# A change to a kernel

A Trainium2 kernel in Tile for eight cores. Each change is traced through the code before it is run; then its result is given, and at the end why.

## The reference

~~~python
import jax, jax.numpy as jnp
from jax import lax
import numpy as np
D_MODEL = 1024
BATCH = 1
SEQ = 1024
DEPTH = 1
HEAD_DIM = 64
SB_HEADS = 8
SB_WIDTH = SB_HEADS * HEAD_DIM
CONV_GROUPS = 4
CONV_WIDTH_CH = CONV_GROUPS * HEAD_DIM
MEM_HEADS = 4
MEM_WIDTH = MEM_HEADS * HEAD_DIM
MIX_WIDTH = SB_WIDTH + CONV_WIDTH_CH + MEM_WIDTH
N_MEM = 256
CONV_K = 3
SB_BLOCK = 128
EPS = 1e-6
SPLIT_POINTS = [
    SB_WIDTH,
    2 * SB_WIDTH,
    3 * SB_WIDTH,
    3 * SB_WIDTH + CONV_WIDTH_CH,
    3 * SB_WIDTH + 2 * CONV_WIDTH_CH,
    3 * SB_WIDTH + 3 * CONV_WIDTH_CH,
    3 * SB_WIDTH + 3 * CONV_WIDTH_CH + MEM_WIDTH,
]
PROJ_WIDTH = 3 * SB_WIDTH + 3 * CONV_WIDTH_CH + MEM_WIDTH + MIX_WIDTH
kernel_name = "hymba_sbattn_shortconv_memxattn"
def _rmsnorm(x, g):
    xf = x.astype(jnp.float32)
    y = xf * lax.rsqrt(jnp.mean(xf * xf, axis=-1, keepdims=True) + EPS)
    return (y * g.astype(jnp.float32)).astype(x.dtype)
def _stick_breaking_attention(q, k, v):
    b, t, h, dh = q.shape
    nblk = t // SB_BLOCK
    scale = dh ** -0.5
    key_pos = jnp.arange(t)
    q_blocks = q.reshape(b, nblk, SB_BLOCK, h, dh).transpose(1, 0, 2, 3, 4)
    starts = jnp.arange(nblk) * SB_BLOCK
    def block(args):
        q_blk, start = args
        q_pos = start + jnp.arange(SB_BLOCK)
        z = jnp.einsum('bqhd,bkhd->bhqk', q_blk, k,
                       preferred_element_type=jnp.float32) * scale
        before = key_pos[None, :] < q_pos[:, None]
        log_not = jnp.where(before, jax.nn.log_sigmoid(-z), 0.0)
        suffix = lax.cumsum(log_not, axis=3, reverse=True) - log_not
        w = jnp.where(before, jnp.exp(jax.nn.log_sigmoid(z) + suffix), 0.0)
        return jnp.einsum('bhqk,bkhd->bqhd', w.astype(v.dtype), v)
    out = lax.map(block, (q_blocks, starts))
    return out.transpose(1, 0, 2, 3, 4).reshape(b, t, h, dh)
def _causal_depthwise_conv(u, w, bias):
    c = u.shape[-1]
    y = lax.conv_general_dilated(
        u, w[:, None, :].astype(u.dtype), window_strides=(1,),
        padding=[(CONV_K - 1, 0)], dimension_numbers=('NWC', 'WIO', 'NWC'),
        feature_group_count=c)
    return y + bias.astype(u.dtype)
def _memory_attention(q, mk, mv):
    s = jnp.einsum('bthd,bmhd->bhtm', q, mk,
                   preferred_element_type=jnp.float32) * (q.shape[-1] ** -0.5)
    p = jax.nn.softmax(s, axis=-1)
    return jnp.einsum('bhtm,bmhd->bthd', p.astype(mv.dtype), mv)
def setup_float32(seed: int = 0) -> dict:
    key = jax.random.key(0)
    ks = jax.random.split(key, 14)
    f32 = jnp.float32
    x = jax.random.normal(ks[0], (BATCH, SEQ, D_MODEL), f32)
    mem = jax.random.normal(ks[1], (BATCH, N_MEM, D_MODEL), f32)
    g_in = 1.0 + 0.02 * jax.random.normal(ks[2], (DEPTH, D_MODEL), f32)
    w_in = jax.random.normal(ks[3], (DEPTH, D_MODEL, PROJ_WIDTH), f32) * D_MODEL ** -0.5
    conv_w = jax.random.normal(ks[4], (DEPTH, CONV_K, CONV_WIDTH_CH), f32) * CONV_K ** -0.5
    conv_b = 0.01 * jax.random.normal(ks[5], (DEPTH, CONV_WIDTH_CH), f32)
    g_mem = 1.0 + 0.02 * jax.random.normal(ks[6], (DEPTH, D_MODEL), f32)
    w_mem_kv = jax.random.normal(ks[7], (DEPTH, D_MODEL, 2 * MEM_WIDTH), f32) * D_MODEL ** -0.5
    g_sb_out = 1.0 + 0.02 * jax.random.normal(ks[8], (DEPTH, SB_WIDTH), f32)
    g_conv_out = 1.0 + 0.02 * jax.random.normal(ks[9], (DEPTH, CONV_WIDTH_CH), f32)
    g_mem_out = 1.0 + 0.02 * jax.random.normal(ks[10], (DEPTH, MEM_WIDTH), f32)
    w_out = jax.random.normal(ks[11], (DEPTH, MIX_WIDTH, D_MODEL), f32) * MIX_WIDTH ** -0.5
    g_final = 1.0 + 0.02 * jax.random.normal(ks[12], (D_MODEL,), f32)
    return {"x": x, "mem": mem, "g_in": g_in, "w_in": w_in, "conv_w": conv_w,
            "conv_b": conv_b, "g_mem": g_mem, "w_mem_kv": w_mem_kv,
            "g_sb_out": g_sb_out, "g_conv_out": g_conv_out, "g_mem_out": g_mem_out,
            "w_out": w_out, "g_final": g_final}
def reference_float32(x, mem, g_in, w_in, conv_w, conv_b, g_mem, w_mem_kv,
              g_sb_out, g_conv_out, g_mem_out, w_out, g_final):
    b, t, _ = x.shape
    for l in range(DEPTH):
        h = _rmsnorm(x, g_in[l])
        proj = h @ w_in[l]
        q_sb, k_sb, v_sb, u_c, b_c, c_c, q_mem, gate = jnp.split(proj, SPLIT_POINTS, axis=-1)
        y_sb = _stick_breaking_attention(
            q_sb.reshape(b, t, SB_HEADS, HEAD_DIM),
            k_sb.reshape(b, t, SB_HEADS, HEAD_DIM),
            v_sb.reshape(b, t, SB_HEADS, HEAD_DIM)).reshape(b, t, SB_WIDTH)
        y_conv = b_c * _causal_depthwise_conv(c_c * u_c, conv_w[l], conv_b[l])
        m = _rmsnorm(mem, g_mem[l])
        mk, mv = jnp.split(m @ w_mem_kv[l], 2, axis=-1)
        nm = mem.shape[1]
        y_mem = _memory_attention(
            q_mem.reshape(b, t, MEM_HEADS, HEAD_DIM),
            mk.reshape(b, nm, MEM_HEADS, HEAD_DIM),
            mv.reshape(b, nm, MEM_HEADS, HEAD_DIM)).reshape(b, t, MEM_WIDTH)
        y = jnp.concatenate([_rmsnorm(y_sb, g_sb_out[l]),
                             _rmsnorm(y_conv, g_conv_out[l]),
                             _rmsnorm(y_mem, g_mem_out[l])], axis=-1)
        x = x + (y * jax.nn.silu(gate)) @ w_out[l]
    return _rmsnorm(x, g_final)
_first_inputs = setup_float32
def setup_float32(seed=0):
    import zlib
    import numpy as np
    out = dict(_first_inputs(seed))
    spreads = {}
    factors = {'g_in': 3.234,
     'conv_b': 64.0,
     'g_mem': 6.955,
     'g_sb_out': 33.684,
     'g_conv_out': 48.437,
     'g_mem_out': 44.203,
     'g_final': 8.356}
    for name, (base, spread) in spreads.items():
        noise = np.random.default_rng([zlib.crc32(name.encode()), seed]).standard_normal(out[name].shape)
        drawn = base * np.exp(spread * noise) if base else spread * noise
        out[name] = __import__('jax').numpy.asarray(drawn.astype(out[name].dtype))
    for name, factor in factors.items():
        out[name] = (out[name] * factor).astype(out[name].dtype)
    return out
_narrow_inputs = setup_float32
def setup_float32(seed=0):
    out = dict(_narrow_inputs(seed))
    wider = {'g_sb_out': 5.62, 'g_conv_out': 5.8, 'g_mem_out': 5.67, 'g_final': 3.26}
    for name, times in wider.items():
        mean = out[name].mean()
        out[name] = (mean + times * (out[name] - mean)).astype(out[name].dtype)
    return out
_drawn_inputs = setup_float32
def setup_float32(seed=0):
    import zlib
    import numpy as np
    out = dict(_drawn_inputs(seed))
    spreads = {}
    factors = {}
    for name, (base, spread) in spreads.items():
        noise = np.random.default_rng([zlib.crc32(name.encode()), seed]).standard_normal(out[name].shape)
        drawn = base * np.exp(spread * noise) if base else spread * noise
        out[name] = __import__('jax').numpy.asarray(drawn.astype(out[name].dtype))
    for name, factor in factors.items():
        out[name] = (out[name] * factor).astype(out[name].dtype)
    return out
def setup_inputs():
    return {k: jnp.asarray(v).astype(jnp.bfloat16) for k, v in setup_float32(0).items()}
def reference(**inputs):
    out = reference_float32(**{k: v.astype(jnp.float32) for k, v in inputs.items()})
    return jax.tree.map(lambda v: v.astype(jnp.bfloat16), out)
~~~

## The kernel

This version passes the check below. Parts that the changes do not touch are left out, as marked.

~~~python
from contextlib import ExitStack
import concourse.bass as bass
import concourse.tile as tile
from concourse import mybir
AF = mybir.ActivationFunctionType
ALU = mybir.AluOpType
AX = mybir.AxisListType
BF = mybir.dt.bfloat16
F32 = mybir.dt.float32
GROUPS = [list(range(8))]
EPS = 1e-6
ALL8 = ("core_a", "core_b", "hbm")
def input_shard_spec():
    return {
        "mem": (None, ALL8, None),
        "g_sb_out": (None, ALL8),
    }
def kernel(tc: tile.TileContext, ins: dict, outs: list) -> None:
    nc = tc.nc
    V, S, T, G, SP = nc.vector, nc.scalar, nc.tensor, nc.gpsimd, nc.sync
    x = ins["x"][0]
    w_in = ins["w_in"][0].rearrange("(k p) n -> p k n", p=128)
    w_kv = ins["w_mem_kv"][0].rearrange("(k p) n -> p k n", p=128)
# ... lines 24 to 30 stand in the diff
            return ps.tile(shape, dt, name=name, tag="A", bufs=7)
        row = lambda a: a.rearrange("(o n) -> o n", o=1)
        col = lambda a: a.rearrange("(p o) -> p o", o=1)
        def sb(shape, dt, name):
            return one.tile(shape, dt, name=name)
        xo, gT = sb([128, 1024], BF, "xo"), sb([128, 8], BF, "gT")
        mh, gM = sb([32, 1024], BF, "mh"), sb([32, 1024], BF, "gM")
        W, Wc, Wkv = sb([128, 8, 256], BF, "W"), sb([128, 8, 192], BF, "Wc"), sb([128, 8, 64], BF, "Wkv")
        WO, gfin, xr = sb([128, 8, 1024], BF, "WO"), sb([128, 1024], BF, "gfin"), sb([128, 1024], BF, "xr")
        gsb, vec = sb([64, 1], BF, "gsb"), sb([6, 256], BF, "vec")
        xT = [sb([128, 8, 8, 64], BF, f"xT{c}") for c in range(2)]
        Rb = sb([128, 2, 8, 64], F32, "Rb")
        memT = sb([128, 8, 8, 32], BF, "memT")
        CV, QM, GM = sb([128, 8, 2, 66], BF, "CV"), sb([32, 8, 2, 64], BF, "QM"), sb([128, 2, 2, 64], BF, "GM")
        MK, MV = sb([32, 8, 256], BF, "MK"), sb([128, 4, 8, 16], BF, "MV")
        AR = [sb([128, 4, 64], BF, f"AR{c}") for c in range(2)]
        ssr = [sb([128, 8], F32, f"ssr{c}") for c in range(2)]
        fin = [sb([64, 8, 1024], BF, f"fin{c}") for c in range(2)]
        RT = [slice(64 * c, 64 * c + 64) for c in range(2)]
        shared = [xT[0][:], xT[1][:], Rb[0:64], memT[:], CV[:], QM[:], GM[:], MK[:], MV[:], AR[0][:], ssr[0][RT[0], :],
                  AR[1][:], ssr[1][RT[1], :], fin[0][:], fin[1][:]]
        S.dma_start(out=gT[:], in_=ins["g_in"][0].rearrange("(k p) -> p k", p=128))
        S.dma_start(out=mh[:], in_=ins["mem"][0])
        pid = SP.partition_id()
        for c in range(2):
            SP.dma_start(out=xo[64 * c:64 * c + 64, :], in_=x[bass.ds(pid * 64 + 512 * c, 64), :])
        SP.dma_start(out=gM[:], in_=row(ins["g_mem"][0]).to_broadcast([32, 1024]))
        wload = lambda i, base: SP.dma_start(out=W[:, :, 64 * i:64 * i + 64], in_=w_in[:, :, bass.ds(pid * 64 + base, 64)])
# ... lines 59 to 62 left out
        S.activation(warm[:, 1:2], warm[:, 0:1], AF.Sigmoid)
        ident = sb([128, 128], BF, "ident")
        G.memset(ident[:], 0.0)
        G.affine_select(out=ident[:], in_=ident[:], compare_op=ALU.not_equal, fill=1.0, base=0,
                        pattern=[[-1, 128]], channel_multiplier=1)
        mhalf = sb([128, 4], F32, "mhalf")
        G.memset(mhalf[:], -0.5)
        msk = sb([128, 128], BF, "msk")
        G.memset(msk[:], 0.0)
        G.affine_select(out=msk[:], in_=msk[:], compare_op=ALU.is_gt, fill=-1e30, base=0,
                        pattern=[[-1, 128]], channel_multiplier=1)
        zeros = sb([128, 1024], BF, "zeros")
        V.memset(zeros[:], 0.0)
        ones = sb([128, 1], BF, "ones")
# ... lines 77 to 88 stand in the diff
            inc = 0
            for o, i, kw in parts:
                inc += cc.remote_dma_broadcast_einops(o, i, remote_sem=sem, **kw)
            cc.wait_inc(sem, inc, acquire=acquire)
        st, rs = sb([128, 2], F32, "st"), sb([128, 2], F32, "rs")
        junk = sb([128, 1024], BF, "junk")
        xTo = sb([128, 8, 2, 64], BF, "xTo")
        identf, ones64 = sb([128, 128], F32, "identf"), sb([128, 64], F32, "ones64")
        G.tensor_copy(identf[:], ident[:])
        G.memset(ones64[:], 1.0)
        S.activation(junk[:], xo[:], AF.Square, accum_out=st[:, 0:1])
        S.activation(junk[0:32, :], mh[:], AF.Square, accum_out=st[0:32, 1:2])
        pts = [ptile([128, 4, 2, 64], BF, f"pt{h}") for h in range(2)]
        for k in range(8):
            T.transpose(pts[k // 4][:, k % 4].rearrange("p a b -> p (a b)"), xo[:, k * 128:(k + 1) * 128], ident[:])
        def xev(c):
            for h in range(2):
                V.tensor_tensor(xTo[:, 4 * h:4 * h + 4, c, :], pts[h][:, :, c, :],
                                gT[:, 4 * h:4 * h + 4].unsqueeze(2).to_broadcast([128, 4, 64]), op=ALU.mult)
        xev(0)
        for i in (128, 192):
            V.tensor_copy(W[0:1, 0, i:i + 1], xTo[0:1, 7, 0, 63:64])
        wload(2, 1024)
        wload(3, 2560)
        SP.dma_start(out=gsb[:], in_=col(ins["g_sb_out"][0]))
        send([(xT[0][:], xTo[:, :, 0, :], dict(repeat="R p k f -> S p k R f"))], [xT[0][:]])
        rsqrt(rs[:, 0:1], st[:, 0:1], 1024)
        xev(1)
        D = sb([128, 128], F32, "D")
        rbo = sb([64, 2, 64], F32, "rbo")
        V.tensor_scalar(D[:], identf[:], rs[:, 0:1], None, op0=ALU.mult)
        prb = ptile([64, 2, 64], F32, "prb")
        T.matmul(prb[:].rearrange("p c f -> p (c f)"), lhsT=ones64[:], rhs=D[:], start=True, stop=True)
        S.copy(rbo[:], prb[:])
# ... lines 123 to 129 stand in the diff
        rsqrt(rs[0:32, 1:2], st[0:32, 1:2], 1024)
        V.scalar_tensor_tensor(mn[:], mh[:], rs[0:32, 1:2], gM[:], op0=ALU.mult, op1=ALU.mult)
        pm = ptile([128, 8, 32], BF, "pm")
        for k in range(8):
            T.transpose(pm[:, k, :], mn[:, k * 128:(k + 1) * 128], ident[0:32, 0:32])
        V.tensor_copy(memTo[:], pm[:])
# ... lines 136 to 147 stand in the diff
        for c in range(2):
            SP.dma_start(out=xr[64 * c:64 * c + 64, :], in_=x[bass.ds(pid * 64 + 512 * c, 64), :])
        for g, (j0, nj, base) in enumerate(((4, 2, 512), (6, 2, 768), (0, 4, 0))):
            for r in range(8):
                rows = 16 * nj
                SP.dma_start(out=WO[16 * r:16 * r + 16, j0:j0 + nj, :],
                             in_=w_out[base + rows * r:base + rows * r + rows, :].rearrange("(j p) n -> p j n", j=nj))
        SP.dma_start(out=gfin[:], in_=row(ins["g_final"]).to_broadcast([128, 1024]))
        qT, kT, vT = sb([64, 1024], BF, "qT"), sb([64, 1024], BF, "kT"), sb([64, 1024], BF, "vT")
        v, gate = sb([128, 8, 64], BF, "v"), sb([64, 1024], BF, "gate")
        A = [sb([64, 512], BF, f"A{c}") for c in range(2)]
        pss = ps.tile([128, 8], F32, name="pss", tag="Q", bufs=1)
        def proj(w, c, m=128):
            p = ptile([m, 512], F32, "pj")
            for k in range(8):
# ... lines 163 to 456 stand in the diff
~~~

## The check

Each version is built for the chip and then run in the instruction-level simulator with its race detector on. The run must end, and the outputs must be finite and agree with the reference within bounds. A version can fail by a data race, a semaphore race, a deadlock, NaN or inf, wrong values, a read of memory that it has not written, or a refusal by the build. The simulator fills memory that was never written with NaN and refuses most reads of bytes that still belong to an earlier tile. Tile gives a tile its slot at its first write; tiles of one tag take their slots in the order in which the code first writes them, while other ready work may be reordered; a deadlock over slots is found when the kernel is built.

## Change 1, to the kernel above

~~~diff
--- before.py
+++ after.py
@@ -24,7 +24,7 @@
     w_out = ins["w_out"][0]
     out = outs[0][0]
     with tc.sbuf_pool(name="one", bufs=1) as one, \
-         tc.sbuf_pool(name="work", bufs=3) as work, \
+         tc.sbuf_pool(name="work", bufs=4) as work, \
          tc.psum_pool(name="ps", bufs=3) as ps, \
          tc.manual_schedule(), ExitStack() as tc_collective:
         def ptile(shape, dt, name):
@@ -77,12 +77,12 @@
         V.memset(ones[:], 1.0)
         Pcv = sb([128, 1026], BF, "Pcv")
         V.memset(Pcv[:, 0:2], 0.0)
-        Ps = [sb([128, 1032], F32, f"P{i}") for i in range(3)]
+        Ps = [sb([128, 1032], F32, f"P{i}") for i in range(4)]
         def rsqrt(dst, ssum, n):
             b = dst.base_partition()
             V.tensor_scalar(dst, ssum, 1.0 / n, EPS, op0=ALU.mult, op1=ALU.add)
             G.tensor_tensor(dst, dst, mhalf[b:b + dst.shape[0], 0:dst.shape[1]], op=ALU.pow)
-        cc = tc_collective.enter_context(tc.collective(replica_groups=GROUPS, shared_outs=shared, sems=10))
+        cc = tc_collective.enter_context(tc.collective(replica_groups=GROUPS, shared_outs=shared, sems=14))
         sems = list(cc.sems)
         def send(parts, acquire):
             sem = sems.pop(0)
@@ -123,7 +123,7 @@
         send([(Rb[0:64], rbo[:], dict(repeat="R p c f -> S p c R f"))], [Rb[0:64]])
         send([(xT[1][:], xTo[:, :, 1, :], dict(repeat="R p k f -> S p k R f"))], [xT[1][:]])
         pw0 = ptile([128, 512], F32, "pw0")
-        for i in range(8):
+        for i in range(5):
             T.matmul(pw0[:], lhsT=ident[:], rhs=zeros[:, 0:512], start=True, stop=True)
         memTo = sb([128, 8, 32], BF, "memTo")
         mn = sb([32, 1024], BF, "mn")
@@ -136,12 +136,12 @@
         send([(memT[:], memTo[:], dict(repeat="R p k f -> S p k R f"))], [memT[:]])
         for t in (Wc, Wkv):
             V.tensor_copy(t[0:1, 0, 0:1], memTo[0:1, 7, 31:32])
-        for i, base in enumerate((1536, 1792, 2048, 3072)):
-            SP.dma_start(out=Wc[:, :, 32 * i:32 * i + 32], in_=w_in[:, :, bass.ds(pid * 32 + base, 32)])
         for i, base in enumerate((2304, 3328)):
             SP.dma_start(out=Wc[:, :, 128 + 32 * i:160 + 32 * i], in_=w_in[:, :, bass.ds(pid * 32 + base, 32)])
         for i in range(2):
             SP.dma_start(out=Wkv[:, :, 32 * i:32 * i + 32], in_=w_kv[:, :, bass.ds(pid * 32 + 256 * i, 32)])
+        for i, base in enumerate((1536, 1792, 2048, 3072)):
+            SP.dma_start(out=Wc[:, :, 32 * i:32 * i + 32], in_=w_in[:, :, bass.ds(pid * 32 + base, 32)])
         for i, name in enumerate(("g_conv_out", "g_mem_out", "conv_b")):
             SP.dma_start(out=vec[i:i + 1, :], in_=row(ins[name][0]))
         SP.dma_start(out=vec[3:6, :], in_=ins["conv_w"][0])
@@ -163,294 +163,336 @@
                 T.matmul(p[:], lhsT=w(k), rhs=xT[c][:, k, :, :].rearrange("p r f -> p (r f)"), start=(k == 0), stop=(k == 7))
             return p
         rbv = lambda c, r0, r1: Rb[r0:r1, c].rearrange("p r f -> p (r f)")
-        hold = {}
-        def qk_pe(c):
-            hold["qk"] = proj(lambda k: W[:, k, 0:128], c)
-        def qk_ev(c):
+        tasks = {}
+        U = {}
+        def task(name, eng, dur, needs, fn, acq=0, rel=0):
+            tasks[name] = (eng, dur, needs, fn, acq, rel)
+        arrive = {"xT0": 10.2, "Rb": 12.4, "xT1": 15.2, "memT": 16.6, "Wvg": 11.6, "Wq": 16.1, "Wkv": 18.5,
+                  "Wc": 20.3, "vec": 20.5, "WOc": 25.0, "WOm": 27.0, "WOs": 31.5}
+        lat = {}
+        def mm_proj(key, w, c):
+            def fn():
+                U[key] = proj(w, c)
+            return fn
+        task("rbcopy", "A", 0.95, ["Rb"], lambda: S.copy(Rb[64:128], Rb[0:64]))
+        for c in range(2):
             sl = slice(c * 512, c * 512 + 512)
-            p = hold["qk"]
-            V.tensor_tensor(kT[:, sl], p[64:128, :], rbv(c, 0, 64), op=ALU.mult)
-            V.tensor_tensor(qT[:, sl], p[0:64, :], rbv(c, 0, 64), op=ALU.mult)
-        def vg_pe(c):
-            hold["vg"] = proj(lambda k: W[:, k, 128:256], c)
-        def vg_ev(c):
-            sl = slice(c * 512, c * 512 + 512)
-            p = hold["vg"]
-            V.tensor_tensor(vT[:, sl], p[0:64, :], rbv(c, 0, 64), op=ALU.mult)
-            hold["g1"] = work.tile([64, 512], BF, name="g1")
-            V.tensor_tensor(hold["g1"][:], p[64:128, :], rbv(c, 0, 64), op=ALU.mult)
-            hold["sg"] = work.tile([64, 512], BF, name="sg")
-            S.activation(hold["sg"][:], hold["g1"][:], AF.Sigmoid)
-        def vt(c):
-            pv = ptile([128, 4, 64], BF, "pv")
-            for b in range(4):
-                T.transpose(pv[:, b, :], vT[:, c * 512 + b * 128:c * 512 + b * 128 + 128], ident[0:64, 0:64])
-            S.copy(v[:, 4 * c:4 * c + 4, :], pv[:])
-        def gate_ev(c):
-            V.scalar_tensor_tensor(gate[:, c * 512:c * 512 + 512], hold["g1"][:], gsb[:], hold["sg"][:], op0=ALU.mult, op1=ALU.mult)
-        order = [0, 1, 2, 3, 7, 6, 5, 4]
-        stt = {}
-        def chunks(i):
-            n = (order[i] + 1) * 128
-            return [(0, n)] if n <= 512 else [(512, n), (0, 512)]
-        def st_z(i):
-            qb = order[i]
+            task(f"qk{c}", "P", 2.1, [f"xT{c}"], mm_proj(f"qk{c}", lambda k: W[:, k, 0:128], c), 1)
+            task(f"vg{c}", "P", 2.1, [f"xT{c}", "Wvg"], mm_proj(f"vg{c}", lambda k: W[:, k, 128:256], c), 1)
+            def ev(dst, key, r0, c=c):
+                return lambda: V.tensor_tensor(dst, U[key][r0:r0 + 64, :], rbv(c, 0, 64), op=ALU.mult)
+            task(f"kT{c}", "D", 0.6, [f"qk{c}", "Rb"], ev(kT[:, sl], f"qk{c}", 64))
+            task(f"qT{c}", "D", 0.6, [f"kT{c}"], ev(qT[:, sl], f"qk{c}", 0), 0, 1)
+            task(f"vT{c}", "D", 0.6, [f"vg{c}", "Rb"], ev(vT[:, sl], f"vg{c}", 0))
+            g1 = sb([64, 512], BF, f"g1{c}")
+            sg = sb([64, 512], BF, f"sg{c}")
+            task(f"g1{c}", "D", 0.6, [f"vT{c}"], ev(g1[:], f"vg{c}", 64), 0, 1)
+            task(f"sg{c}", "A", 0.52, [f"g1{c}"], lambda g1=g1, sg=sg: S.activation(sg[:], g1[:], AF.Sigmoid))
+            task(f"gate{c}", "D", 0.66, [f"sg{c}"], lambda g1=g1, sg=sg, sl=sl: V.scalar_tensor_tensor(
+                gate[:, sl], g1[:], gsb[:], sg[:], op0=ALU.mult, op1=ALU.mult))
+            def vt(c=c):
+                pv = U["pv", c] = ptile([128, 4, 64], BF, "pv")
+                for b in range(4):
+                    T.transpose(pv[:, b, :], vT[:, c * 512 + b * 128:c * 512 + b * 128 + 128], ident[0:64, 0:64])
+            task(f"vt{c}", "P", 0.25, [f"vT{c}"], vt, 1)
+            task(f"v{c}", "A", 0.27, [f"vt{c}"], lambda c=c: S.copy(v[:, 4 * c:4 * c + 4, :], U["pv", c][:]), 0, 1)
+        sigmoids = ["sg0", "sg1"]
+        order = (0, 1, 2, 3, 7, 6, 5, 4)
+        for i, qb in enumerate(order):
+            reuse = [f"pv{order[i - 4]}"] if i >= 4 else []
+            n = (qb + 1) * 128
             qs = slice(qb * 128, qb * 128 + 128)
-            nb = work.tile([128, 1024], F32, name="nb")
-            stt[i] = dict(nb=nb, pw={}, n=(qb + 1) * 128)
-            for ci, (c0, c1) in enumerate(chunks(i)):
+            cq = qb // 4
+            chunks = [(0, n)] if n <= 512 else [(512, n), (0, 512)]
+            bt = {}
+            def alloc(bt=bt, i=i, n=n):
+                bt["nb"] = work.tile([128, 1024], F32, name="nb")
+                bt["w"] = work.tile([128, 1024], BF, name="w")
+                bt["wT"] = work.tile([128, 8, 128], BF, name="wT")
+                bt["P"] = Ps[i % 4]
+                V.memset(bt["P"][:, n:n + 1], 1.0)
+            for ci, (c0, c1) in enumerate(chunks):
                 m = c1 - c0
-                z = ptile([128, 512], F32, "z")
-                T.matmul(z[:, 0:m], lhsT=qT[:, qs], rhs=kT[:, c0:c1], start=True, stop=ci > 0)
-                if ci == 0:
-                    T.matmul(z[:, m - 128:m], lhsT=ident[:], rhs=msk[:], start=False, stop=True)
-                S.activation(nb[:, c0:c1], z[:, 0:m], AF.Sigmoid, scale=-0.125)
-        def st_scan(i):
-            n, nb, P = stt[i]["n"], stt[i]["nb"], Ps[i % 3]
-            w = work.tile([128, 1024], BF, name="w")
-            stt[i]["w"] = w
-            V.memset(P[:, n:n + 1], 1.0)
-            for c0, c1 in chunks(i):
-                V.tensor_tensor_scan(P[:, c0:c1][:, ::-1], nb[:, c0:c1][:, ::-1], zeros[:, 0:c1 - c0],
-                                     1.0 if c1 == n else P[:, c1:c1 + 1], op0=ALU.mult, op1=ALU.add)
-                G.tensor_tensor(w[:, c0:c1], P[:, c0 + 1:c1 + 1], P[:, c0:c1], op=ALU.subtract)
-        def st_t(i):
-            w = stt[i]["w"]
-            wT = work.tile([128, 8, 128], BF, name="wT")
-            stt[i]["wT"] = wT
-            for c0, c1 in chunks(i):
-                b0, b1 = c0 // 128, c1 // 128
-                pw = ptile([128, 4, 128], BF, "pw")
-                for b in range(b0, b1):
-                    T.transpose(pw[:, b - b0, :], w[:, b * 128:b * 128 + 128], ident[:])
-                S.copy(wT[:, b0:b1, :], pw[:, 0:b1 - b0, :])
-        def st_pv(i):
-            qb = order[i]
-            wT = stt[i]["wT"]
-            py = ptile([64, 128], F32, "py")
-            for b in range(qb, -1, -1):
-                T.matmul(py[:], lhsT=v[:, b, :], rhs=wT[:, b, :], start=(b == qb), stop=(b == 0))
-            y2 = work.tile([64, 128], BF, name="y2")
-            o = (qb % 4) * 128
-            V.tensor_tensor(A[qb // 4][:, o:o + 128], py[:], gate[:, qb * 128:qb * 128 + 128], op=ALU.mult)
-            S.activation(y2[:], py[:], AF.Square)
-            stt[i]["y2"] = y2
-        def st_ss(i):
-            T.matmul(pss[:, order[i]:order[i] + 1], lhsT=stt[i]["y2"][:], rhs=ones[0:64, :], start=True, stop=True)
+                def z(bt=bt, ci=ci, c0=c0, c1=c1, m=m, qs=qs, alloc=alloc):
+                    if ci == 0:
+                        alloc()
+                    p = bt["z", ci] = ptile([128, 512], F32, "z")
+                    T.matmul(p[:, 0:m], lhsT=qT[:, qs], rhs=kT[:, c0:c1], start=True, stop=ci > 0)
+                    if ci == 0:
+                        T.matmul(p[:, m - 128:m], lhsT=ident[:], rhs=msk[:], start=False, stop=True)
+                def nb(bt=bt, ci=ci, c0=c0, c1=c1, m=m):
+                    S.activation(bt["nb"][:, c0:c1], bt["z", ci][:, 0:m], AF.Sigmoid, scale=-0.125)
+                def scan(bt=bt, c0=c0, c1=c1, m=m, n=n):
+                    P = bt["P"]
+                    V.tensor_tensor_scan(P[:, c0:c1][:, ::-1], bt["nb"][:, c0:c1][:, ::-1], zeros[:, 0:m],
+                                         1.0 if c1 == n else P[:, c1:c1 + 1], op0=ALU.mult, op1=ALU.add)
+                def wd(bt=bt, c0=c0, c1=c1):
+                    P = bt["P"]
+                    G.tensor_tensor(bt["w"][:, c0:c1], P[:, c0 + 1:c1 + 1], P[:, c0:c1], op=ALU.subtract)
+                def tr(bt=bt, ci=ci, c0=c0, c1=c1):
+                    pw = bt["pw", ci] = ptile([128, 4, 128], BF, "pw")
+                    for b in range(c0 // 128, c1 // 128):
+                        T.transpose(pw[:, b - c0 // 128, :], bt["w"][:, b * 128:b * 128 + 128], ident[:])
+                def tev(bt=bt, ci=ci, c0=c0, c1=c1, m=m):
+                    S.copy(bt["wT"][:, c0 // 128:c1 // 128, :], bt["pw", ci][:, 0:m // 128, :])
+                k = f"{qb}.{ci}"
+                task("z" + k, "P", m * .00051 + (.29 if ci == 0 else .11), [f"qT{cq}", f"kT{c0 // 512}"] + reuse, z, 1)
+                task("nb" + k, "A", m * .00083 + .06, ["z" + k], nb, 0, 1)
+                sigmoids.append("nb" + k)
+                task("scan" + k, "D", m * .00213 + .06, ["nb" + k] + ([f"scan{qb}.0"] if ci else []), scan)
+                task("w" + k, "G", m * .0022 + .13, ["scan" + k], wd)
+                task("t" + k, "P", m * .00051 + .05, ["w" + k], tr, 1)
+                task("e" + k, "A", m * .00083 + .06, ["t" + k], tev, 0, 1)
+            def pv(bt=bt, qb=qb):
+                py = bt["py"] = ptile([64, 128], F32, "py")
+                for b in range(qb, -1, -1):
+                    T.matmul(py[:], lhsT=v[:, b, :], rhs=bt["wT"][:, b, :], start=(b == qb), stop=(b == 0))
+            def am(bt=bt, qb=qb, qs=qs):
+                o = (qb % 4) * 128
+                V.tensor_tensor(A[qb // 4][:, o:o + 128], bt["py"][:], gate[:, qs], op=ALU.mult)
+            def y2(bt=bt):
+                bt["y2"] = work.tile([64, 128], BF, name="y2")
+                S.activation(bt["y2"][:], bt["py"][:], AF.Square)
+            def ss(bt=bt, qb=qb):
+                T.matmul(pss[:, qb:qb + 1], lhsT=bt["y2"][:], rhs=ones[0:64, :], start=True, stop=True)
+            task(f"pv{qb}", "P", .066 * qb + .2, [f"e{qb}.{j}" for j in range(len(chunks))] + [f"v{j}" for j in range(cq + 1)], pv, 1)
+            task(f"A{qb}", "D", .2, [f"pv{qb}", f"gate{cq}"], am)
+            task(f"y2{qb}", "A", .16, [f"A{qb}"], y2, 0, 1)
+            task(f"ss{qb}", "P", .1, [f"y2{qb}"], ss)
         Pqm = sb([64, 1024], BF, "Pqm")
-        def cproj_pe(c):
-            hold["cp", c] = proj(lambda k: Wc[:, k, 0:128], c)
-        def cproj_ev(c):
-            V.tensor_tensor(Pcv[:, 2 + 512 * c:514 + 512 * c], hold["cp", c][:], rbv(c, 0, 128), op=ALU.mult)
-        def qproj_pe():
-            p = hold["qp"] = ptile([128, 512], F32, "pq")
+        a2a = dict(rearrange="R (j p) S f -> S (R p) j f", sizes={"p": 16})
+        def qproj():
+            p = U["qp"] = ptile([128, 512], F32, "pq")
             for k in range(8):
                 for c in range(2):
                     T.matmul(p[64 * c:64 * c + 64, :], lhsT=Wc[:, k, 128:192], rhs=xT[c][:, k, :, :].rearrange("p r f -> p (r f)"),
                              start=(k == 0), stop=(k == 7), tile_position=(0, 64 * c))
-        def qproj_ev():
-            for c in range(2):
-                V.tensor_tensor(Pqm[:, 512 * c:512 * c + 512], hold["qp"][64 * c:64 * c + 64, :], rbv(c, 0, 64), op=ALU.mult)
-        def cexchange():
-            parts = []
-            a2a = dict(rearrange="R (j p) S f -> S (R p) j f", sizes={"p": 16})
-            for c in range(2):
+        task("qproj", "P", 2.2, ["xT0", "xT1", "Wq"], qproj, 1)
+        for c in range(2):
+            task(f"qev{c}", "D", .6, ["qproj", "Rb"] + ([f"qev0"] if c else []), lambda c=c: V.tensor_tensor(
+                Pqm[:, 512 * c:512 * c + 512], U["qp"][64 * c:64 * c + 64, :], rbv(c, 0, 64), op=ALU.mult), 0, c)
+            task(f"cproj{c}", "P", 2.1, [f"xT{c}", "Wc"], mm_proj(f"cp{c}", lambda k: Wc[:, k, 0:128], c), 1)
+            task(f"cev{c}", "D", .6, [f"cproj{c}", "rbcopy"], lambda c=c: V.tensor_tensor(
+                Pcv[:, 2 + 512 * c:514 + 512 * c], U[f"cp{c}"][:], rbv(c, 0, 128), op=ALU.mult), 0, 1)
+            def csend(c=c):
                 a = Pcv[:, 512 * c:512 * c + 512].rearrange("p (s f) -> p s f", s=8)
                 ap = [list(t) for t in a.ap]
                 ap[-1][1] = 66
-                parts.append((CV[:, :, c, :], bass.AP(a.tensor, a.offset, ap), a2a))
+                send([(CV[:, :, c, :], bass.AP(a.tensor, a.offset, ap), a2a)], [CV[:, :, c, :]])
+            task(f"csend{c}", "G", .1, [f"cev{j}" for j in range(c + 1)], csend)
+            lat[f"csend{c}"] = 2.0
+        def qsend():
+            parts = []
             for c in range(2):
                 sl = slice(512 * c, 512 * c + 512)
                 parts.append((QM[:, :, c, :], Pqm[0:32, sl].rearrange("p (s f) -> p s f", s=8), dict(rearrange="R p S f -> S p R f")))
                 parts.append((GM[:, :, c, :], Pqm[32:64, sl].rearrange("p (s f) -> p s f", s=8), a2a))
-            send(parts, [CV[:], QM[:], GM[:]])
+            send(parts, [QM[:], GM[:]])
+        task("qsend", "G", .2, ["qev0", "qev1"], qsend)
+        lat["qsend"] = 2.0
         mko, mvo = sb([32, 256], BF, "mko"), sb([128, 4, 16], BF, "mvo")
-        def memkv_pe():
-            p = hold["mk"] = ptile([32, 256], F32, "pmk")
+        def mk_pe():
+            p = U["mk"] = ptile([32, 256], F32, "pmk")
             for k in range(8):
                 T.matmul(p[:], lhsT=Wkv[:, k, 0:32], rhs=memT[:, k, :, :].rearrange("p r f -> p (r f)"), start=(k == 0), stop=(k == 7))
-            p = hold["mv"] = ptile([128, 2, 32], F32, "pmv")
+        def mv_pe():
+            p = U["mv"] = ptile([128, 2, 32], F32, "pmv")
             for b in range(2):
                 for k in range(8):
                     T.matmul(p[:, b, :], lhsT=memT[:, k, 4 * b:4 * b + 4, :].rearrange("p r f -> p (r f)"), rhs=Wkv[:, k, 32:64],
                              start=(k == 0), stop=(k == 7))
-        def memkv_ev():
-            S.copy(mko[:], hold["mk"][:])
-            S.copy(mvo[:].rearrange("p a b -> p (a b)"), hold["mv"][:].rearrange("p a b -> p (a b)"))
-            send([(MK[:], mko[:], dict(repeat="R p m -> S p R m")),
-                  (MV[:], mvo[:], dict(repeat="R q g p -> S q g R p"))], [MK[:], MV[:]])
+        task("mkpe", "P", 1.15, ["memT", "Wkv"], mk_pe, 1)
+        task("mvpe", "P", .45, ["memT", "Wkv"], mv_pe, 1)
+        task("mkev", "A", .27, ["mkpe"], lambda: S.copy(mko[:], U["mk"][:]), 0, 1)
+        task("mvev", "A", .1, ["mvpe"], lambda: S.copy(mvo[:].rearrange("p a b -> p (a b)"), U["mv"][:].rearrange("p a b -> p (a b)")), 0, 1)
+        task("kvsend", "G", .1, ["mkev", "mvev"], lambda: send([(MK[:], mko[:], dict(repeat="R p m -> S p R m")),
+                                                                (MV[:], mvo[:], dict(repeat="R q g p -> S q g R p"))], [MK[:], MV[:]]))
+        lat["kvsend"] = 2.3
         vecp, vecT = sb([6, 2, 128], BF, "vecp"), sb([128, 2, 6], BF, "vecT")
-        def vectors():
-            V.tensor_copy(vecp[:].rearrange("v j (r p) -> v r j p", p=16), vec[:].rearrange("v (r j p) -> v r j p", j=2, p=16))
-            pvc = ptile([128, 2, 6], BF, "pvc")
+        def vec_t():
+            p = U["vec"] = ptile([128, 2, 6], BF, "pvc")
             for j in range(2):
-                T.transpose(pvc[:, j, :], vecp[:, j, :], ident[0:6, 0:6])
-            V.tensor_copy(vecT[:], pvc[:])
+                T.transpose(p[:, j, :], vecp[:, j, :], ident[0:6, 0:6])
+        task("vecp", "D", .14, ["vec"], lambda: V.tensor_copy(vecp[:].rearrange("v j (r p) -> v r j p", p=16),
+                                                             vec[:].rearrange("v (r j p) -> v r j p", j=2, p=16)))
+        task("vect", "P", .15, ["vecp"], vec_t, 1)
+        task("vecT", "D", .07, ["vect"], lambda: V.tensor_copy(vecT[:], U["vec"][:]), 0, 1)
         Ao, Y2o = sb([128, 4, 128], BF, "Ao"), sb([128, 4, 128], BF, "Y2o")
         gco, sgo = sb([128, 4, 128], BF, "gco"), sb([128, 4, 128], BF, "sgo")
         rgo, h0 = sb([128, 2], F32, "rgo"), sb([128, 1024], F32, "h0")
         f4 = lambda t: t.rearrange("p b (c f) -> p b c f", c=2)
-        def gates():
-            gsrc = [CV[:, 6:8, :, 2:66], GM[:]]
-            for i in range(2):
-                s = slice(2 * i, 2 * i + 2)
-                S.activation(f4(sgo[:, s, :]), gsrc[i], AF.Sigmoid)
+        gsrc = [CV[:, 6:8, :, 2:66], GM[:]]
+        for i, arr in enumerate((["csend0", "csend1"], ["qsend"])):
+            s = slice(2 * i, 2 * i + 2)
+            task(f"sgo{i}", "A", .31, arr, lambda i=i, s=s: S.activation(f4(sgo[:, s, :]), gsrc[i], AF.Sigmoid))
+            sigmoids.append(f"sgo{i}")
+            def gt(i=i, s=s):
                 for b in range(2):
                     V.scalar_tensor_tensor(f4(gco[:, s, :])[:, b], gsrc[i][:, b], vecT[:, b, i:i + 1],
                                            f4(sgo[:, s, :])[:, b], op0=ALU.mult, op1=ALU.mult)
-        def conv():
-            cu, tt = sb([128, 2, 2, 66], F32, "cu"), sb([128, 2, 2, 64], F32, "tt")
-            yc = sb([128, 2, 2, 64], F32, "yc")
-            V.tensor_tensor(cu[:], CV[:, 4:6], CV[:, 0:2], op=ALU.mult)
+            task(f"gco{i}", "D", .53, [f"sgo{i}", "vecT"], gt)
+        cu, tt = sb([128, 2, 2, 66], F32, "cu"), sb([128, 2, 2, 64], F32, "tt")
+        yc = sb([128, 2, 2, 64], F32, "yc")
+        ycf = yc[:].rearrange("p b c f -> p b (c f)")
+        def taps():
             for b in range(2):
                 V.tensor_scalar(tt[:, b], cu[:, b, :, 2:66], vecT[:, b, 5:6], vecT[:, b, 2:3], op0=ALU.mult, op1=ALU.add)
                 V.scalar_tensor_tensor(tt[:, b], cu[:, b, :, 1:65], vecT[:, b, 4:5], tt[:, b], op0=ALU.mult, op1=ALU.add)
                 V.scalar_tensor_tensor(tt[:, b], cu[:, b, :, 0:64], vecT[:, b, 3:4], tt[:, b], op0=ALU.mult, op1=ALU.add)
-            V.tensor_tensor(yc[:], CV[:, 2:4, :, 2:66], tt[:], op=ALU.mult)
-            ycf = yc[:].rearrange("p b c f -> p b (c f)")
-            S.activation(Y2o[:, 0:2, :], ycf, AF.Square)
-            V.tensor_tensor(Ao[:, 0:2, :], ycf, gco[:, 0:2, :], op=ALU.mult)
+        task("cu", "D", .34, ["csend0", "csend1"], lambda: V.tensor_tensor(cu[:], CV[:, 4:6], CV[:, 0:2], op=ALU.mult))
+        task("taps", "D", 1.7, ["cu", "vecT"], taps)
+        task("yc", "D", .34, ["taps"], lambda: V.tensor_tensor(yc[:], CV[:, 2:4, :, 2:66], tt[:], op=ALU.mult))
+        task("Y2c", "A", .31, ["yc"], lambda: S.activation(Y2o[:, 0:2, :], ycf, AF.Square))
+        task("Aoc", "D", .34, ["yc", "gco0"], lambda: V.tensor_tensor(Ao[:, 0:2, :], ycf, gco[:, 0:2, :], op=ALU.mult))
         mx, den = sb([128, 4], F32, "mx"), sb([128, 4], F32, "den")
         e, eb = sb([128, 4, 256], BF, "e"), sb([128, 4, 256], BF, "eb")
-        def memscores():
-            scs = [ptile([128, 2, 256], F32, f"sc{i}") for i in range(2)]
-            for h in range(4):
-                for i in range(2):
-                    T.matmul(scs[h // 2][:, h % 2, :], lhsT=QM[:, 2 * h + i, :, :].rearrange("p c f -> p (c f)"), rhs=MK[:, 2 * h + i, :],
-                             start=(i == 0), stop=(i == 1))
-            for i in range(2):
-                V.reduce_max(mx[:, 2 * i:2 * i + 2], scs[i][:], axis=AX.X, negate=True)
-            V.tensor_scalar(mx[:], mx[:], 0.125, None, op0=ALU.mult)
-            for h in range(4):
-                S.activation(e[:, h, :], scs[h // 2][:, h % 2, :], AF.Exp, scale=0.125, bias=mx[:, h:h + 1], accum_out=den[:, h:h + 1])
-            V.reciprocal(den[:], den[:])
-            for h in range(4):
-                S.mul(eb[:, h, :], e[:, h, :], den[:, h:h + 1])
-        def mempv():
-            pp = ptile([128, 4, 2, 128], BF, "pp")
-            for h in range(4):
-                for b in range(2):
-                    T.transpose(pp[:, h, b, :], eb[:, h, b * 128:b * 128 + 128], ident[:])
-            pT = sb([128, 4, 2, 128], BF, "pT")
-            S.copy(pT[:], pp[:])
-            pmy = ptile([128, 2, 128], F32, "pmy")
-            for h in range(4):
+        for a in range(2):
+            def sc(a=a):
+                p = U["sc", a] = ptile([128, 2, 256], F32, "sc")
+                for hh in range(2):
+                    for j in range(2):
+                        r = 4 * a + 2 * hh + j
+                        T.matmul(p[:, hh, :], lhsT=QM[:, r, :, :].rearrange("p c f -> p (c f)"), rhs=MK[:, r, :],
+                                 start=(j == 0), stop=(j == 1))
+            def mxf(a=a):
+                V.reduce_max(mx[:, 2 * a:2 * a + 2], U["sc", a][:], axis=AX.X, negate=True)
+            def ex(a=a):
+                for hh in range(2):
+                    S.activation(e[:, 2 * a + hh, :], U["sc", a][:, hh, :], AF.Exp, scale=0.125,
+                                 bias=mx[:, 2 * a + hh:2 * a + hh + 1], accum_out=den[:, 2 * a + hh:2 * a + hh + 1])
+            def nrm(a=a):
+                V.reciprocal(den[:, 2 * a:2 * a + 2], den[:, 2 * a:2 * a + 2])
+                for hh in range(2 * a, 2 * a + 2):
+                    V.tensor_scalar(eb[:, hh, :], e[:, hh, :], den[:, hh:hh + 1], None, op0=ALU.mult)
+            def mxs(a=a):
+                V.tensor_scalar(mx[:, 2 * a:2 * a + 2], mx[:, 2 * a:2 * a + 2], 0.125, None, op0=ALU.mult)
+            def ptr(a=a):
+                p = U["pp", a] = ptile([128, 2, 2, 128], BF, "pp")
+                for hh in range(2):
+                    for b in range(2):
+                        T.transpose(p[:, hh, b, :], eb[:, 2 * a + hh, b * 128:b * 128 + 128], ident[:])
+            task(f"sc{a}", "P", .7, ["qsend", "kvsend"], sc, 1)
+            task(f"mx{a}", "D", .6, [f"sc{a}"], mxf)
+            task(f"mxs{a}", "D", .07, [f"mx{a}"], mxs)
+            task(f"ex{a}", "A", .9 + (0 if a else 1.28), [f"mxs{a}"] + (sigmoids if a == 0 else ["ex0"]), ex, 0, 1)
+            task(f"nrm{a}", "D", .5, [f"ex{a}"], nrm)
+            task(f"ptr{a}", "P", .35, [f"nrm{a}"], ptr, 1)
+            task(f"pT{a}", "A", .48, [f"ptr{a}"], lambda a=a: S.copy(pT[:, 2 * a:2 * a + 2], U["pp", a][:]), 0, 1)
+        pT = sb([128, 4, 2, 128], BF, "pT")
+        def pmy():
+            p = U["pmy"] = ptile([128, 2, 128], F32, "pmy")
+            for hh in range(4):
                 for j in range(2):
                     for b in range(2):
-                        T.matmul(pmy[32 * h:32 * h + 32, j, :], lhsT=MV[:, 2 * b + j, 2 * h:2 * h + 2, :].rearrange("q r p -> q (r p)"),
-                                 rhs=pT[:, h, b, :], start=(b == 0), stop=(b == 1), tile_position=(0, 32 * h))
-            S.activation(Y2o[:, 2:4, :], pmy[:], AF.Square)
-            V.tensor_tensor(Ao[:, 2:4, :], pmy[:], gco[:, 2:4, :], op=ALU.mult)
-        def oacc(lhs, j0, j1, dst, sc, src, r0, r1):
+                        T.matmul(p[32 * hh:32 * hh + 32, j, :], lhsT=MV[:, 2 * b + j, 2 * hh:2 * hh + 2, :].rearrange("q r p -> q (r p)"),
+                                 rhs=pT[:, hh, b, :], start=(b == 0), stop=(b == 1), tile_position=(0, 32 * hh))
+        task("pmy", "P", .6, ["pT0", "pT1"], pmy, 1)
+        task("Aom", "D", .34, ["pmy", "gco1"], lambda: V.tensor_tensor(Ao[:, 2:4, :], U["pmy"][:], gco[:, 2:4, :], op=ALU.mult))
+        task("Y2m", "A", .26, ["Aom"], lambda: S.activation(Y2o[:, 2:4, :], U["pmy"][:], AF.Square), 0, 1)
+        for g, nm in enumerate("cm"):
+            def so(g=g):
+                p = U["pso", g] = ptile([128, 1], F32, "pso")
+                for b in range(2):
+                    T.matmul(p[:], lhsT=Y2o[:, 2 * g + b, :], rhs=ones[:], start=(b == 0), stop=(b == 1))
+            task("so" + nm, "P", .15, ["Y2" + nm], so, 1)
+            task("rg" + nm, "D", .07, ["so" + nm], lambda g=g: V.tensor_scalar(
+                rgo[:, g:g + 1], U["pso", g][:], 1.0 / 256, EPS, op0=ALU.mult, op1=ALU.add), 0, 1)
+            task("rp" + nm, "G", .5, ["rg" + nm], lambda g=g: G.tensor_tensor(rgo[:, g:g + 1], rgo[:, g:g + 1], mhalf[:, 0:1], op=ALU.pow))
             for nn in range(2):
                 ns = slice(nn * 512, nn * 512 + 512)
-                po = ptile([128, 512], F32, "po")
-                for j in range(j0, j1):
-                    T.matmul(po[r0:r1, :], lhsT=lhs(j), rhs=WO[:, j, ns], start=(j == j0), stop=(j == j1 - 1))
-                V.scalar_tensor_tensor(dst[r0:r1, ns], po[r0:r1, :], sc, src[r0:r1, ns], op0=ALU.mult, op1=ALU.add)
-        def others(g):
-            if g == 0:
-                pso = ptile([128, 2], F32, "pso")
-                for i in range(2):
-                    for b in range(2):
-                        T.matmul(pso[:, i:i + 1], lhsT=Y2o[:, 2 * i + b, :], rhs=ones[:], start=(b == 0), stop=(b == 1))
-                rsqrt(rgo[:], pso[:], 256)
-            oacc(lambda j: Ao[:, j - 4, :], 4 + 2 * g, 6 + 2 * g, h0, rgo[:, g:g + 1], xr if g == 0 else h0, 0, 128)
+                def po(g=g, nn=nn, ns=ns):
+                    p = U["po", g, nn] = ptile([128, 512], F32, "po")
+                    for j in range(2):
+                        T.matmul(p[:], lhsT=Ao[:, 2 * g + j, :], rhs=WO[:, 4 + 2 * g + j, ns], start=(j == 0), stop=(j == 1))
+                def hh0(g=g, nn=nn, ns=ns):
+                    V.scalar_tensor_tensor(h0[:, ns], U["po", g, nn][:], rgo[:, g:g + 1], (h0 if g else xr)[:, ns],
+                                           op0=ALU.mult, op1=ALU.add)
+                task(f"po{nm}{nn}", "P", .6, ["Ao" + nm, "WO" + nm], po, 1)
+                task(f"h0{nm}{nn}", "D", .66, [f"po{nm}{nn}", "rp" + nm] + ([f"h0c{nn}"] if g else []), hh0, 0, 1)
         sso = [sb([64, 8, 1], F32, f"sso{c}") for c in range(2)]
         sst, rsb = sb([128, 1], F32, "sst"), sb([128, 1], F32, "rsb")
         h, fs, ho = sb([128, 1024], F32, "h"), sb([128, 4], F32, "fs"), sb([128, 1024], BF, "ho")
-        def exchange(c):
+        for c in range(2):
             R = RT[c]
-            sv = sso[c][:, :, 0].rearrange("f (a e) -> f e a", e=2)
-            V.tensor_copy(sv[:, 0], pss[0:64, 4 * c:4 * c + 4])
-            V.tensor_copy(sv[:, 1], pss[64:128, 4 * c:4 * c + 4])
-            send([(AR[c][:], A[c][:].rearrange("p (s f) -> p s f", s=8),
-                   dict(rearrange="R (j p) S f -> S (R p) j f", sizes={"p": 16})),
-                  (ssr[c][R, :].rearrange("p (r o) -> p r o", o=1), sso[c][:], dict(rearrange="R p S f -> S p R f"))],
-                 [AR[c][:], ssr[c][R, :]])
-        def finish(c):
-            R = RT[c]
-            V.reduce_sum(sst[R, :], ssr[c][R, :], axis=AX.X)
-            rsqrt(rsb[R, :], sst[R, :], 512)
-            oacc(lambda j: AR[c][:, j, :], 0, 4, h, rsb[R, :], h0, 64 * c, 64 * c + 64)
+            def so2(c=c):
+                sv = sso[c][:, :, 0].rearrange("f (a e) -> f e a", e=2)
+                V.tensor_copy(sv[:, 0], pss[0:64, 4 * c:4 * c + 4])
+                V.tensor_copy(sv[:, 1], pss[64:128, 4 * c:4 * c + 4])
+            def rr(c=c, R=R):
+                V.reduce_sum(sst[R, :], ssr[c][R, :], axis=AX.X)
+                V.tensor_scalar(rsb[R, :], sst[R, :], 1.0 / 512, EPS, op0=ALU.mult, op1=ALU.add)
+            def powr(t, R=R):
+                return lambda: G.tensor_tensor(t[R], t[R], mhalf[R, 0:1], op=ALU.pow)
+            task(f"asend{c}", "G", .1, [f"A{4 * c + j}" for j in range(4)], lambda c=c: send(
+                [(AR[c][:], A[c][:].rearrange("p (s f) -> p s f", s=8), a2a)], [AR[c][:]]))
+            task(f"sso{c}", "D", .14, [f"ss{4 * c + j}" for j in range(4)], so2)
+            task(f"ssend{c}", "G", .1, [f"sso{c}"], lambda c=c, R=R: send(
+                [(ssr[c][R, :].rearrange("p (r o) -> p r o", o=1), sso[c][:], dict(rearrange="R p S f -> S p R f"))], [ssr[c][R, :]]))
+            lat[f"asend{c}"] = lat[f"ssend{c}"] = 1.9
+            task(f"rr{c}", "D", .16, [f"ssend{c}"], rr)
+            task(f"rrp{c}", "G", .5, [f"rr{c}"], powr(rsb))
             for nn in range(2):
                 ns = slice(nn * 512, nn * 512 + 512)
-                S.activation(junk[R, ns], h[R, ns], AF.Square, accum_out=fs[R, nn:nn + 1])
-            V.tensor_tensor(fs[R, 2:3], fs[R, 0:1], fs[R, 1:2], op=ALU.add)
-            rsqrt(fs[R, 3:4], fs[R, 2:3], 1024)
-            V.scalar_tensor_tensor(ho[R, :], h[R, :], fs[R, 3:4], gfin[R, :], op0=ALU.mult, op1=ALU.mult)
-            send([(fin[c][:], ho[R, :], dict(repeat="R p f -> S p R f"))], [fin[c][:]])
-            SP.dma_start(out=out[512 * c:512 * c + 512, :].rearrange("(r p) d -> p r d", r=8), in_=fin[c][:])
-        qk_pe(0)
-        qk_ev(0)
-        S.copy(Rb[64:128], Rb[0:64])
-        vg_pe(0)
-        st_z(0)
-        vg_ev(0)
-        st_z(1)
-        st_scan(0)
-        qk_pe(1)
-        vt(0)
-        st_scan(1)
-        gate_ev(0)
-        st_t(0)
-        st_z(2)
-        st_scan(2)
-        qk_ev(1)
-        vg_pe(1)
-        st_t(1)
-        st_pv(0)
-        st_z(3)
-        vg_ev(1)
-        st_scan(3)
-        cproj_pe(0)
-        st_t(2)
-        st_pv(1)
-        st_ss(0)
-        st_z(4)
-        vt(1)
-        gate_ev(1)
-        cproj_pe(1)
-        st_scan(4)
-        st_t(3)
-        st_pv(2)
-        st_ss(1)
-        cproj_ev(0)
-        st_z(5)
-        qproj_pe()
-        cproj_ev(1)
-        st_pv(3)
-        st_ss(2)
-        st_scan(5)
-        memkv_pe()
-        st_t(4)
-        qproj_ev()
-        cexchange()
-        st_z(6)
-        st_ss(3)
-        vectors()
-        memkv_ev()
-        st_scan(6)
-        exchange(0)
-        st_pv(4)
-        st_t(5)
-        st_z(7)
-        st_ss(4)
-        gates()
-        st_scan(7)
-        st_pv(5)
-        st_t(6)
-        conv()
-        st_ss(5)
-        memscores()
-        st_pv(6)
-        st_t(7)
-        st_ss(6)
-        st_pv(7)
-        st_ss(7)
-        exchange(1)
-        mempv()
-        others(0)
-        others(1)
-        finish(0)
-        finish(1)
+                def po2(c=c, nn=nn, ns=ns, R=R):
+                    p = U["pos", c, nn] = ptile([128, 512], F32, "po")
+                    for j in range(4):
+                        T.matmul(p[R, :], lhsT=AR[c][:, j, :], rhs=WO[:, j, ns], start=(j == 0), stop=(j == 3))
+                def hf(c=c, nn=nn, ns=ns, R=R):
+                    V.scalar_tensor_tensor(h[R, ns], U["pos", c, nn][R, :], rsb[R, :], h0[R, ns], op0=ALU.mult, op1=ALU.add)
+                def sq(nn=nn, ns=ns, R=R):
+                    S.activation(junk[R, ns], h[R, ns], AF.Square, accum_out=fs[R, nn:nn + 1])
+                task(f"pos{c}{nn}", "P", 1.1, [f"asend{c}", "WOs"], po2, 1)
+                task(f"h{c}{nn}", "D", .66, [f"pos{c}{nn}", f"rrp{c}", f"h0m{nn}"], hf, 0, 1)
+                task(f"sq{c}{nn}", "A", .62, [f"h{c}{nn}"], sq)
+            def fsf(R=R):
+                V.tensor_tensor(fs[R, 2:3], fs[R, 0:1], fs[R, 1:2], op=ALU.add)
+                V.tensor_scalar(fs[R, 3:4], fs[R, 2:3], 1.0 / 1024, EPS, op0=ALU.mult, op1=ALU.add)
+            def fin_send(c=c, R=R):
+                send([(fin[c][:], ho[R, :], dict(repeat="R p f -> S p R f"))], [fin[c][:]])
+                SP.dma_start(out=out[512 * c:512 * c + 512, :].rearrange("(r p) d -> p r d", r=8), in_=fin[c][:])
+            task(f"fs{c}", "D", .2, [f"sq{c}0", f"sq{c}1"], fsf)
+            task(f"fp{c}", "G", .5, [f"fs{c}"], powr(fs[:, 3:4]))
+            task(f"ho{c}", "D", 1.2, [f"fp{c}"], lambda R=R: V.scalar_tensor_tensor(
+                ho[R, :], h[R, :], fs[R, 3:4], gfin[R, :], op0=ALU.mult, op1=ALU.mult))
+            task(f"fsend{c}", "G", .1, [f"ho{c}"], fin_send)
+            lat[f"fsend{c}"] = 7.5
+        HOP = 0.12
+        rank = {}
+        users = {}
+        for nm, t in tasks.items():
+            for d in t[2]:
+                users.setdefault(d, []).append(nm)
+        def up(nm):
+            if nm not in rank:
+                rank[nm] = tasks[nm][1] + lat.get(nm, 0) + max((up(u) for u in users.get(nm, ())), default=0)
+            return rank[nm]
+        for nm in tasks:
+            up(nm)
+        done = dict(arrive)
+        free = {k: 0.0 for k in "PADG"}
+        left = set(tasks)
+        banks, frees, now = 7, [], 0.0
+        while left:
+            banks += sum(1 for f in frees if f <= now)
+            frees = [f for f in frees if f > now]
+            started = False
+            for eng in "PADG":
+                if free[eng] > now:
+                    continue
+                ready = [nm for nm in left if tasks[nm][0] == eng and tasks[nm][4] <= banks
+                         and all(d in done and done[d] <= now for d in tasks[nm][2])]
+                if not ready:
+                    continue
+                nm = max(ready, key=lambda q: (rank[q], q))
+                _, dur, _, fn, acq, rel = tasks[nm]
+                fn()
+                left.discard(nm)
+                free[eng] = now + dur
+                done[nm] = now + dur + HOP + lat.get(nm, 0)
+                banks -= acq
+                frees += [now + dur + HOP] * rel
+                started = True
+            if not started:
+                times = [t for t in [*free.values(), *done.values(), *frees] if t > now]
+                assert times, sorted(left)
+                now = min(times)
~~~

### Trace

1. The hunks, in order.
 - `work` bufs 3 to 4 (tags nb, w, wT, y2); `Ps` 3 to 4 tiles; `sems` 10 to 14.
 - `pw0` warm matmuls 8 to 5; the `Wc` column loads 128:192 and `Wkv` now go before columns 0:128.
 - The hand-written order becomes `tasks`, emitted by a Python list scheduler with `banks = 7`.
 - `g1`, `sg` move to pool `one`.
 - The sends are split: CV per c, QM+GM, AR and ssr apart. Softmax, `pso` and output matmuls are split. The pow ops become G tasks.

2. Semaphores. `sem = sems.pop(0)` is called once per send: xT0, Rb, xT1, memT (4); csend0/1, qsend, kvsend (8); asend0/1, ssend0/1 (12); fsend0/1 (14). 14 equals `sems=14`. The schedule depends on constants only and ties break by name, so all cores pop in one order. No semaphore serves two sends.

3. SBUF bytes per partition.
 - Inputs and shared tiles: xo, mh, gM 6144; W 4096, Wc 3072, Wkv 1024; WO 16384; gfin, xr 4096; vec 512; xT 16384; Rb 4096; memT 4096; CV 2112; QM 2048; GM 512; MK 4096; MV 1024; AR 1024; ssr 64; fin 32768. About 103,552.
 - The rest of `one`: ident, msk 512; zeros 2048; Pcv 2052; Ps 4*4128 = 16512; junk, xTo, mn 6144; identf, ones64, D, rbo, memTo 2304; qT, kT, vT 6144; v 1024; gate, A 4096; g1, sg 4096; Pqm 2048; mko, mvo, vecp 1152; Ao to sgo 4096; h0 4096; cu, tt, yc 3104; e, eb 4096; pT 2048; h, ho 6144; sso 64. About 71,780.
 - `work`: 4*(4096+2048+2048+256) = 33,792.
 - Sum about 209,124, plus a few hundred for small tiles and padding. The Trainium skill's SBUF page gives about 208 KiB usable, 212,992. It fits by under 4 KiB; lines 59 to 62 are left out and the visible use of `warm` is two columns.

4. PSUM slots. Tag A has 7 banks and pss one, 8 in all. Does every acquire meet a release after the last reader? qk is released at `qT`, which needs `kT`; vg at `g1`, after `vT`; z at nb; t at e; pv at y2, which needs A; qproj at `qev1`, which needs `qev0`; sc at ex, after mx and mxs; pmy at Y2m, after Aom; so, po and pos at their only reader. `tasks[nm][4] <= banks` puts each releasing instruction into the program before the acquiring one. At most 7 tiles are live in emission order, so no slot cycle arises from a free pool.

5. Work slots. `reuse = [f"pv{order[i - 4]}"]` holds block i until pv of block i-4, which needs every e, hence every t, w and scan. One block per residue mod 4 is live, matching 4 slots and `Ps[i % 4]`. y2 has no such guard, but its reader ss needs only y2, and pv of the second four comes after scans of up to 1.15 each plus the G work, which leaves P room for the first ss tasks.

6. Can `nb` run before `alloc`? `alloc()` is called only where `ci == 0`, and the z and nb of chunk 1 have no dependence on z.0. For qb 4:
 - up(scan4.1) is about 17.747 and up(ex0) 17.77; every nb also feeds ex0 through `sigmoids`.
 - z4.1 = .371+.485+17.77 = 18.626; z4.0 = .355+.166+.333+17.747 = 18.601.
 So z4.1 is emitted first. If nb4.1 came before z4.0, `bt["nb"]` would raise KeyError. For qb 7, 6, 5 z.0 ranks 20.13, 19.62, 19.11 against 18.80, 18.73, 18.67, so their allocation leads.

7. Following the clock for qb 4.
 - P: qk0 10.2, vg0 12.3, z3 14.4, z2, qk1 15.44, qproj 17.54, mk 19.74, cproj0 20.89, cproj1, z1 25.09, mv, z0, vg1 to 28.41, vt0, t0 to t3 to 29.52, pv0, pv1, z7.0 29.98, z6.0, pv2, sc0 31.35, z5.0, pv3 to 32.87, z7.1, z6.1, z5.1 to 33.98, z4.1 to 34.35.
 - A0 and A1 find D idle near 30, so their banks return. Banks held near 34: sc0 (until ex0), pv2 and pv3 (D is on scans, then mx0), z6.1, z5.1; z7.1 was returned at 33.97. Two are free: z4.1 takes one, z4.0 the other at 34.35.
 - nb4.1 cannot start before 34.47, and A is in nb5.1 until about 34.82.
 Nothing ready on P ranks above 18.601 at 34.35; sc0 (19.14) is already out. `alloc` precedes nb4.1. The estimate is by hand, with about one bank of margin, so some risk stays.

8. Closures. Names that vary in loops are bound by defaults (`c=c`, `bt=bt`, `R=R`, `g=g`) or by the `ev`, `mm_proj` and `powr` arguments. `pT` is bound after its lambdas but before any runs. `e` and `h` are not rebound afterwards. `qproj` has its own c.

9. CV halves. csend0 reads Pcv columns 0 to 7*64+65 = 513; cev0 writes 2:514 and the memset 0:2. csend1 reads 512 to 1025 and needs both cev. cev1 writes from 514, clear of csend0's source. Readers of CV need both sends, and each half is named in its own `acquire`.

10. Operand rules. `rg` is a V read of PSUM into `rgo`; the pow on G has only SBUF operands, as GpSimd has no PSUM access per the Trainium skill's PSUM page. `t[R]` and `mhalf[R, 0:1]` start at the same partition, 0 or 64. `nrm` uses fp32 `den` as a [P,1] scalar. The ss matmuls and the V reads of pss share a bank, but they belong to one tile, whose accesses are ordered.

11. First writes. `Rb[64:128]` is filled by `rbcopy`, needed by cev. `vecT` precedes gco and taps; gco0 precedes Aoc; `P[:, n:n+1]` is set in `alloc` before its scan. The `arrive` times shape order only; the loads are real writes that the reads depend on. Moving the `Wc` loads changes no bytes: the anchor at `t[0:1, 0, 0:1]` is still overwritten by the column load at 0:32.

12. Weighing. No fault is established. The riskiest new access is `bt["nb"]` in nb4.1: z4.0 goes out right after z4.1 while a bank remains, and `if ci == 0: alloc()` closes it by the clock above. Next come the SBUF margin and bank pressure. The forecast is a pass.

Verdict before the run: it passes the check (chance of passing: 77 in 100).

### Result

The version passed the check.

## Why change 1 passed

A near version gave wrong values:

~~~text
AssertionError: relative error 2.411155e-01 > 2e-2
assert 0.24111551052488714 < 0.02
~~~

From that version to this one:

~~~diff
--- before.py
+++ after.py
@@ -198,5 +198,7 @@
             task(f"v{c}", "A", 0.27, [f"vt{c}"], lambda c=c: S.copy(v[:, 4 * c:4 * c + 4, :], U["pv", c][:]), 0, 1)
         sigmoids = ["sg0", "sg1"]
-        for i, qb in enumerate((0, 1, 2, 3, 7, 6, 5, 4)):
+        order = (0, 1, 2, 3, 7, 6, 5, 4)
+        for i, qb in enumerate(order):
+            reuse = [f"pv{order[i - 4]}"] if i >= 4 else []
             n = (qb + 1) * 128
             qs = slice(qb * 128, qb * 128 + 128)
@@ -235,5 +237,5 @@
                     S.copy(bt["wT"][:, c0 // 128:c1 // 128, :], bt["pw", ci][:, 0:m // 128, :])
                 k = f"{qb}.{ci}"
-                task("z" + k, "P", m * .00051 + (.29 if ci == 0 else .11), [f"qT{cq}", f"kT{c0 // 512}"], z, 1)
+                task("z" + k, "P", m * .00051 + (.29 if ci == 0 else .11), [f"qT{cq}", f"kT{c0 // 512}"] + reuse, z, 1)
                 task("nb" + k, "A", m * .00083 + .06, ["z" + k], nb, 0, 1)
                 sigmoids.append("nb" + k)
~~~

The risk is a Python-level reorder of the uses of a buffer that Tile does not rotate. `bt["P"] = Ps[i % 4]` fixes four tiles by block index, so block pairs 0/7, 1/6, 2/5 and 3/4 share one. The emitter calls `fn()` by its simulated clock, taking the highest rank among the ready tasks of an engine, and Tile orders accesses as emitted, so it honours whatever interleaving results.

`reuse` adds `pv{order[i - 4]}` to every later `z`. That pv needs all `e` of its block, hence every `t`, `w` and `scan`: the earlier block's last read of P is emitted before the later block's `alloc` memset or scan.

The near version lacks only this need. Its z7.0 waited for `qT1` and `kT1` alone, with rank about 20.13, so it could be emitted before the low-ranked early blocks were done. A scan or `alloc` memset of one block could then land between a write of P by its partner and the partner's `wd` read of it. For blocks 0 and 7, for example, scan7.1 writes columns 0 to 511, among them column 128, which w0 should read as the 1.0 set by `alloc`. The result is finite, ordered and wrong: `relative error 2.411155e-01 > 2e-2`. The message names no pair, so which blocks collided is not established. The rule comes from the code.

On a chip. No chip run of this version is shown, and a pass in the simulator leaves that open.

The trace in hindsight. Step 5 decided it: it names `reuse` and `Ps[i % 4]` and follows pv back through e, t, w and scan. Step 12 nevertheless ranked `bt["nb"]` in nb4.1 as riskiest; the near run shows the P tiles were the fragile place. Step 7 has one slip that changes none of the times it gives: `cproj0` and `cproj1` tie in rank, and the tie goes to the larger name, so `cproj1` is emitted first; both last 2.1. The rank figures of step 6 (17.747, 17.77, 18.626, 18.601) and the byte sums of step 3 (103,552, 71,780, 33,792, 209,124) recount the same.

Step 7 rests on a hand-run clock, and its bank count is an estimate; step 3 leaves out lines 59 to 62. The pass settles the doubts over `alloc` order, SBUF space and the y2 slots for these constants.

To carry over. When a change emits instructions from a priority list, check that each hand-indexed buffer such as `Ps[i % 4]` has an explicit need holding the next user behind the last reader of the previous one, because Tile keeps the emitted order even when that order is wrong.
